# A change to a kernel

A Trainium2 kernel in Tile. Each change is traced through the code before it is run; then its result is given, and at the end why.

## The inputs

From the reference program:

~~~python
D_MODEL = 1024
BATCH = 1
SEQ = 512
DEPTH = 2
N_MIXERS = 2
N_ATTN_LAYERS = (DEPTH + 1) // 2
N_MLSTM_LAYERS = DEPTH // 2
DIL_CONFIGS = ((128, 1), (512, 4), (2048, 16))
N_GROUPS = len(DIL_CONFIGS)
ATTN_HEADS = 8
ATTN_HEAD_DIM = 128
ATTN_WIDTH = ATTN_HEADS * ATTN_HEAD_DIM
ATTN_IN_WIDTH = N_GROUPS * 3 * ATTN_WIDTH
ROT_DIM = ATTN_HEAD_DIM // 4
ROPE_THETA = 500000.0
BLOCK = 128
MLSTM_HEADS = 8
MLSTM_QK_DIM = D_MODEL // 2 // MLSTM_HEADS
MLSTM_V_DIM = D_MODEL // MLSTM_HEADS
QK_WIDTH = MLSTM_HEADS * MLSTM_QK_DIM
MLSTM_IN_WIDTH = 2 * QK_WIDTH + 2 * D_MODEL + 2 * MLSTM_HEADS
MLSTM_CHUNK = 64
CONV_WIDTH = 4
D_FF = -(-8 * D_MODEL // (3 * 256)) * 256
RMS_EPS = 1e-6
kernel_name = 'hybrid_dilated_attn_mlstm'
_drawn_inputs = setup_inputs
def setup_inputs(seed: int = 0) -> dict:
    key = jax.random.key(seed)
    ks = jax.random.split(key, 20)
    def dense(k, shape, fan_in):
        return jax.random.normal(k, shape, jnp.float32) * (fan_in ** -0.5)
    def gain(k, shape):
        return 1.0 + 0.05 * jax.random.normal(k, shape, jnp.float32)
    x = jax.random.normal(ks[0], (BATCH, SEQ, D_MODEL), jnp.float32)
    offset = jax.random.randint(ks[1], (BATCH, 1), 0, 4096, dtype=jnp.int32)
    positions = offset + jnp.arange(SEQ, dtype=jnp.int32)[None, :]
    return {
        'x': x,
        'positions': positions,
        'attn_norm': gain(ks[2], (N_ATTN_LAYERS, D_MODEL)),
        'attn_w_in': dense(ks[3], (N_ATTN_LAYERS, D_MODEL, ATTN_IN_WIDTH), D_MODEL),
        'attn_w_out': dense(ks[4], (N_ATTN_LAYERS, ATTN_WIDTH, D_MODEL), ATTN_WIDTH),
        'mlstm_norm': gain(ks[5], (N_MLSTM_LAYERS, D_MODEL)),
        'mlstm_w_in': dense(ks[6], (N_MLSTM_LAYERS, D_MODEL, MLSTM_IN_WIDTH), D_MODEL),
        'mlstm_conv_w': dense(ks[7], (N_MLSTM_LAYERS, CONV_WIDTH, 2 * QK_WIDTH), CONV_WIDTH),
        'mlstm_conv_b': 0.02 * jax.random.normal(ks[8], (N_MLSTM_LAYERS, 2 * QK_WIDTH), jnp.float32),
        'mlstm_ig_bias': 0.1 * jax.random.normal(ks[9], (N_MLSTM_LAYERS, MLSTM_HEADS), jnp.float32),
        'mlstm_fg_bias': 3.0 + 0.1 * jax.random.normal(ks[10], (N_MLSTM_LAYERS, MLSTM_HEADS), jnp.float32),
        'mlstm_head_gain': gain(ks[11], (N_MLSTM_LAYERS, D_MODEL)),
        'mlstm_w_out': dense(ks[12], (N_MLSTM_LAYERS, D_MODEL, D_MODEL), D_MODEL),
        'ffn_norm': gain(ks[13], (DEPTH, D_MODEL)),
        'ffn_w_in': dense(ks[14], (DEPTH, D_MODEL, 2 * D_FF), D_MODEL),
        'ffn_w_out': dense(ks[15], (DEPTH, D_FF, D_MODEL), D_FF),
        'final_norm': gain(ks[16], (D_MODEL,)),
    }
def setup_inputs(seed=0):
    import zlib
    import numpy as np
    out = dict(_drawn_inputs(seed))
    spreads = {}
    factors = {'attn_norm': 2.711,
     'mlstm_conv_b': 4.767,
     'mlstm_ig_bias': 200.0,
     'mlstm_fg_bias': 32.08,
     'mlstm_head_gain': 5.13}
    for name, (base, spread) in spreads.items():
        noise = np.random.default_rng([zlib.crc32(name.encode()), seed]).standard_normal(out[name].shape)
        drawn = base * np.exp(spread * noise) if base else spread * noise
        out[name] = jnp.asarray(drawn.astype(out[name].dtype))
    for name, factor in factors.items():
        out[name] = (out[name] * factor).astype(out[name].dtype)
    return out
~~~

## The kernel

This version passes the check below. Parts that the changes do not touch are left out, as marked.

~~~python
import itertools
import math
from contextlib import ExitStack
import numpy as np
import concourse.bass as bass
import concourse.tile as tile
from concourse import mybir
from concourse._compat import with_exitstack
F32 = mybir.dt.float32
F32R = mybir.dt.float32r
I32 = mybir.dt.int32
AF = mybir.ActivationFunctionType
ALU = mybir.AluOpType
AX = mybir.AxisListType
P = 128
SEQ = 512
D = 1024
KC = D // P
TB = SEQ // P
HEADS = 8
D_FF = 2816
FC = D_FF // P
EPS = 1e-6
NEG = -1e30
QK_SCALE = 128.0 ** -0.5
TWO_PI = 2.0 * math.pi
ROUND = 1.5 * 2.0 ** 23
# ... lines 28 to 30 left out
PT_BUFS = 4
W_BUFS = 3
SPLITS = [(0, 0), (0, 1), (1, 0)]
K_ID, K_MA, K_M2, K_GA, K_GB, K_MC, K_MB, K_INV, K_SGN, K_END = (
    0, 128, 384, 512, 640, 768, 772, 776, 777, 778)
def shape_constants():
# ... lines 37 to 49 left out
    c[:, K_INV] = np.tile(inv, 8)
    c[:, K_SGN] = np.where(np.arange(P) % 32 < 16, -1.0, 1.0)
    return c
@with_exitstack
def tile_hybrid_dilated_attn_mlstm(
# ... lines 55 to 57 left out
):
# ... lines 59 to 61 left out
    def pool(stack, name, **kw):
        return stack.enter_context(tc.tile_pool(name=name, bufs=1, **kw))
# ... lines 64 to 66 left out
    ps = pool(ctx, "psum", space=bass.MemoryType.PSUM)
    def tap(name, ap):
        if dbg is not None and name in dbg:
            nc.sync.dma_start(dbg[name], ap.bitcast(F32) if ap.dtype == F32R else ap)
    cst = cp.tile([P, K_END], F32, name="cst")
# ... lines 72 to 77 left out
    attn_rows = cp.tile([KC, P], F32, name="attn_rows")
    nc.scalar.dma_start(attn_rows, attn_norm.rearrange("a (r p) -> (a r) p", p=P))
    ones = cp.tile([P, P], F32, name="ones")
    nc.vector.memset(ones, 1.0)
    warm = cp.tile([P, 1], F32, name="warm")
    nc.scalar.activation(warm, ones[:, 0:1], AF.Sin)
    cols = cp.tile([P, 80], F32, name="cols")
    rows = cp.tile([80 - KC, P], F32, name="rows")
    row_of = {"attn": 0}
    def load_rows():
        r0 = KC
        nc.gpsimd.dma_start(cst[:, P:], consts[:, P:])
        for key, src in (
            ("mlstm", mlstm_norm[0:1]), ("ffn", ffn_norm), ("head", mlstm_head_gain[0:1]),
            ("convb", mlstm_conv_b[0:1]), ("convw", mlstm_conv_w[0]),
        ):
            flat = src.rearrange("a (r p) -> (a r) p", p=P)
            n = flat.shape[0]
            row_of[key] = r0
            nc.gpsimd.dma_start(rows[r0 - KC:r0 - KC + n, :], flat)
            r0 += n
    def transpose_rows():
        tp = ps.tile([P, 512], F32, tag="t", name="rowsT", bufs=1)
        nc.tensor.transpose(tp[:, :80 - KC], rows, ident[:80 - KC, :80 - KC])
        nc.vector.tensor_copy(cols[:, KC:], tp[:, :80 - KC])
    def col(key, i):
        return cols[:, row_of[key] + i:row_of[key] + i + 1]
    later = []
    tick = [0]
    order = itertools.count()
    def defer(n, fn):
        later.append((tick[0] + n, next(order), fn))
    def advance():
        tick[0] += 1
        run_deferred(lambda t: t <= tick[0])
    def run_deferred(due=lambda t: True):
        while True:
            ready = sorted((e for e in later if due(e[0])), key=lambda e: e[:2])
            if not ready:
                return
            later.remove(ready[0])
            ready[0][2]()
    def acc_tile(name):
        return ps.tile([P, 512], F32, tag="acc", name=name, bufs=3)
    def rsqrt_newton(tp_pool, v, n, name, y=None):
        if y is None:
            y = tp_pool.tile([P, n], F32, tag="rs_y%d" % n, name=name + "_y", bufs=2)
        a = tp_pool.tile([P, n], F32, tag="rs_a%d" % n, name=name + "_a", bufs=2)
        nc.vector.tensor_single_scalar(a.bitcast(I32), v.bitcast(I32), 1, op=ALU.arith_shift_right)
        nc.vector.tensor_scalar(y.bitcast(I32), a.bitcast(I32), -1, 0x5F3759DF, op0=ALU.mult, op1=ALU.add)
        for _ in range(3):
            nc.vector.scalar_tensor_tensor(a, y, -0.5, y, op0=ALU.mult, op1=ALU.mult)
            nc.vector.tensor_tensor(a, a, v, op=ALU.mult)
            nc.vector.scalar_tensor_tensor(y, a, 1.5, y, op0=ALU.add, op1=ALU.mult)
        return y
    def load_chunk(src, shape, name):
        n = int(np.prod(shape[1:]))
        view = lambda t: t[:, :n].rearrange("p (a b) -> p a b", a=shape[1])
        raw = wp.tile([P, 1024], F32, tag="wraw", name=name + "_w", bufs=W_BUFS)
        if isinstance(src, list):
            w = n // shape[1] // len(src)
            for i, s in enumerate(src):
                nc.sync.dma_start(view(raw)[:, :, i * w:(i + 1) * w], s)
        else:
            nc.sync.dma_start(view(raw), src)
        return raw, n, view, name
    def split_chunk(chunk):
        raw, n, view, name = chunk
        hi = wp.tile([P, 1024], F32R, tag="whi", name=name + "_h", bufs=W_BUFS)
        lo = wp.tile([P, 1024], F32R, tag="wlo", name=name + "_l", bufs=W_BUFS)
        nc.scalar.activation(hi[:, :n], raw[:, :n], AF.Copy)
        nc.vector.tensor_tensor(lo[:, :n], raw[:, :n], hi[:, :n].bitcast(F32), op=ALU.subtract)
        return view(hi), view(lo)
    def split_weights(src, shape, name):
        return split_chunk(load_chunk(src, shape, name))
    def weight_chunk(w2d, ch, c0, n, name):
        rows = slice(ch * 4 * P, (ch * 4 + n) * P)
        if isinstance(w2d, list):
            src = [w[rows, c:c + P].rearrange("(k p) n -> p k n", p=P) for w, c in w2d]
        else:
            src = w2d[rows, c0:c0 + 256].rearrange("(k p) n -> p k n", p=P)
        return load_chunk(src, [P, n, 256], name)
    def split_act(hi, lo, src, gain):
        if gain is None:
            nc.scalar.activation(hi, src, AF.Copy)
            nc.vector.tensor_tensor(lo, src, hi.bitcast(F32), op=ALU.subtract)
        else:
            nc.scalar.activation(hi, src, AF.Copy, scale=gain)
            nc.vector.scalar_tensor_tensor(lo, src, gain, hi.bitcast(F32), op0=ALU.mult, op1=ALU.subtract)
    def x_tiles(name):
        hi = [xp.tile([P, SEQ], F32R, tag="xh%d" % k, name="%s_h%d" % (name, k)) for k in range(KC)]
        lo = [xp.tile([P, SEQ], F32R, tag="xl%d" % k, name="%s_l%d" % (name, k)) for k in range(KC)]
        return hi, lo
    def project(pairs, w2d, c0, nk, evac, name, hook=None, ready=()):
        hi, lo = pairs
        acc = [acc_tile("%s_%d" % (name, m)) for m in range(2)]
        for ch in range((nk + 3) // 4):
            n = min(4, nk - 4 * ch)
            whl = ready[ch] if ready else split_chunk(weight_chunk(w2d, ch, c0, n, "%s_k%d" % (name, ch)))
            for m in range(2):
                for k in range(n):
                    kk = 4 * ch + k
                    for a, b in SPLITS:
                        nc.tensor.matmul(
                            acc[m], whl[a][:, k, m * P:(m + 1) * P], (hi, lo)[b][kk],
                            start=(kk == 0 and (a, b) == SPLITS[0]),
                            stop=(kk == nk - 1 and (a, b) == SPLITS[-1]))
                if 4 * ch + n == nk:
                    if hook is not None and m == 0:
                        hook()
                    evac(m, acc[m])
            advance()
    def project_tokens(pairs, w2d, c0, evac, name, tok=lambda t, tb: t[:, tb * P:(tb + 1) * P]):
        acc = [acc_tile("%s_%d" % (name, m)) for m in range(2)]
        for ch in range(KC // 4):
            whl = split_chunk(weight_chunk(w2d, ch, c0, 4, "%s_k%d" % (name, ch)))
            for m in range(2):
                for i in range(2):
                    for k in range(4):
                        kk = ch * 4 + k
                        for a, b in SPLITS:
                            nc.tensor.matmul(
                                acc[m][:, i * 256:(i + 1) * 256],
                                tok(pairs[a][kk], 2 * m + i), whl[b][:, k, :],
                                start=(kk == 0 and i == 0 and (a, b) == SPLITS[0]),
                                stop=(kk == KC - 1 and (a, b) == SPLITS[-1]),
                                skip_group_check=True)
                if ch == KC // 4 - 1:
                    evac(m, acc[m])
            advance()
    def transpose_into(dst_ps, i, src, n=P):
        nc.tensor.transpose(dst_ps[:, i * n:(i + 1) * n], src, ident)
    def inverse_rms(v, name, box=None):
        r = npl.tile([P, TB], F32, tag="rtok", name=name + "r", bufs=2)
        rbc = npl.tile([P, SEQ], F32, tag="rbc", name=name + "rbc")
        parts = {}
        def finish():
            nc.vector.tensor_scalar(v, v, 1.0 / D, EPS, op0=ALU.mult, op1=ALU.add)
            rsqrt_newton(npl, v, TB, name + "r", r)
            dg = parts["dg"] = npl.tile([P, SEQ], F32, tag="ssum", name=name + "dg")
            for tb in range(TB):
                nc.vector.tensor_scalar(dg[:, tb * P:(tb + 1) * P], ident, r[:, tb:tb + 1], None, op0=ALU.mult)
        def hook():
            bp = ps.tile([P, 512], F32, tag="t", name=name + "bc", bufs=1)
            nc.tensor.matmul(bp, ones, parts["dg"], start=True, stop=True)
            nc.vector.tensor_copy(rbc, bp)
        if box is None:
            finish()
        else:
            box["finish"] = finish
        return rbc, r, hook
    w_in = attn_w_in[0]
    hp = pool(ctx, "h")
    npl = pool(ctx, "norm")
    h = [hp.tile([P, SEQ], F32, name="h%d" % k) for k in range(KC)]
    with ExitStack() as actx:
        ap = pool(actx, "attn")
        first_w = []
        def tok_tile(name):
            return ap.tile([P, 2, SEQ], F32, tag="qk", name=name, bufs=8)
        xt = {}
        for hf in range(2):
# ... lines 240 to 244 left out
            first_w.append(weight_chunk(w_in, hf, 0, 4, "first%d" % hf))
        pair = x_tiles("xa")
        banks = [("s", 2), ("o", 2), ("s", 2), ("o", 2), ("t", 1), ("acc", 3), ("s", 2), ("o", 2)]
        xps = {}
        def x_in(k):
            tag, bufs = banks[k]
            tp = xps[k] = ps.tile([P, 512], F32, tag=tag, name="xT%d" % k, bufs=bufs)
            for tb in range(TB):
                transpose_into(tp, tb, xt[k // 4, tb // 2][:, tb % 2, (k % 4) * P:(k % 4 + 1) * P])
            if k == 0:
                tp0 = ps.tile([P, 512], F32, tag="t", name="arT", bufs=1)
                nc.tensor.transpose(tp0[:, :KC], attn_rows, ident[:KC, :KC])
                nc.vector.tensor_copy(cols[:, :KC], tp0[:, :KC])
            split_act(pair[0][k], pair[1][k], tp, col("attn", k))
        def x_keep(k):
            nc.vector.tensor_copy(h[k], xps[k])
# ... lines 261 to 274 left out
        ss = ap.tile([P, 2, TB], F32, name="x_ss")
        for hf in range(2):
            for tb in range(TB):
                sq = npl.tile([P, SEQ], F32, tag="sq", name="x_sq", bufs=2)
                nc.scalar.activation(sq, xt[hf, tb // 2][:, tb % 2, :], AF.Square, accum_out=ss[:, hf, tb:tb + 1])
        v = npl.tile([P, TB], F32, tag="rs_v4", name="xv", bufs=2)
        nc.vector.tensor_tensor(v, ss[:, 0], ss[:, 1], op=ALU.add)
        rbc, rtok, bc_hook = inverse_rms(v, "x")
        rdil = ap.tile([P, TB], F32, name="rdil")
        def dilated_rstd():
            ex = ap.tile([P, TB, 4], F32, name="rdil_ex")
            nc.vector.tensor_tensor(ex, rtok.unsqueeze(2).to_broadcast([P, TB, 4]),
                                    cst[:, K_MC:K_MC + 4].unsqueeze(1).to_broadcast([P, TB, 4]), op=ALU.mult)
            tp = ps.tile([P, 512], F32, tag="t", name="rdil_ps", bufs=1)
            nc.tensor.matmul(tp[:, :16], cst[:, K_GA:K_GA + P], ex.rearrange("p b c -> p (b c)"),
                             start=True, stop=True)
            ex2 = ap.tile([P, 4, TB], F32, name="rdil_ex2")
            nc.vector.tensor_tensor(ex2, tp[:, :16].rearrange("p (b c) -> p c b", b=TB),
                                    cst[:, K_MB:K_MB + 4].unsqueeze(1).to_broadcast([P, 4, TB]), op=ALU.mult)
            nc.vector.tensor_reduce(rdil, ex2, axis=AX.X, op=ALU.add)
        defer(5, transpose_rows)
        defer(5, dilated_rstd)
        R = 32
        cosn = ap.tile([R, SEQ], F32, name="cosn")
        sinn = ap.tile([R, SEQ], F32, name="sinn")
        cosp = ap.tile([R, SEQ], F32, name="cosp")
        sinp = ap.tile([R, SEQ], F32, name="sinp")
        def permuted(t):
            return t.rearrange("p (j c) -> p c j", c=4)
        def grouped(t):
            return t.rearrange("p (c j) -> p c j", c=4)
        posi = ap.tile([R, SEQ], I32, tag="rt", name="posi", bufs=2)
        nc.gpsimd.dma_start(posi, positions[0:1, :].to_broadcast([R, SEQ]))
        load_rows()
        def rope_tables():
            ang = ap.tile([R, SEQ], F32, tag="p0", name="ang", bufs=2)
            nc.vector.tensor_copy(ang, posi)
            nc.vector.tensor_scalar(ang, ang, cst[:R, K_INV:K_INV + 1], None, op0=ALU.mult)
            n = ap.tile([R, SEQ], F32, tag="p0", name="turns", bufs=2)
# ... lines 314 to 328 left out
        def rotate(t, cos, sin):
            sh = ap.tile([R, 2, SEQ], F32, tag="rt", name="rot", bufs=2)
            nc.vector.stream_shuffle(sh, t[:R], shift)
            cb = cos.unsqueeze(1).to_broadcast([R, 2, SEQ])
            sb = sin.unsqueeze(1).to_broadcast([R, 2, SEQ])
            nc.gpsimd.tensor_tensor(t[:R], t[:R], cb, op=ALU.mult)
            nc.vector.tensor_tensor(sh, sh, sb, op=ALU.mult)
            nc.vector.tensor_tensor(t[:R], t[:R], sh, op=ALU.add)
        o_heads = [ap.tile([P, SEQ], F32, name="oT%d" % k) for k in range(HEADS)]
        def attention_pair(pr):
            nm = "a%d" % pr
            mx = ap.tile([P, 3, 2, 4], F32, tag="mx", name=nm + "mx", bufs=2)
            own = ap.tile([P, 2, 2, 2, 4], F32, tag="own", name=nm + "own", bufs=2)
            oth = ap.tile([P, 2, 2, 2, 4], F32, tag="oth", name=nm + "oth", bufs=2)
            p0, p12, pts, vt = {}, {}, {}, []
            def scores(g, i, q, k):
                if g == 0:
                    p0[i] = ap.tile([P, 7, P], F32, tag="p0", name="%sp0_%d" % (nm, i), bufs=2)
                    for b2 in range(2):
                        sp = ps.tile([P, 512], F32, tag="s", name="%ss0" % nm, bufs=2)
# ... lines 349 to 360 left out
                else:
                    if g == 1:
                        p12[i] = ap.tile([P, 8, P], F32, tag="p12", name="%sp12_%d" % (nm, i), bufs=2)
                    sp = ps.tile([P, 512], F32, tag="s", name="%ss%d" % (nm, g), bufs=2)
# ... lines 365 to 370 left out
            def exponentials():
                nc.vector.tensor_copy(own[:, 0, 0], mx[:, 0])
                nc.vector.tensor_tensor(own[:, 0, 1], mx[:, 1], mx[:, 2], op=ALU.max)
                nb = ap.tile([P, 2, 2, 4], F32, tag="nb", name=nm + "nb", bufs=2)
                nc.vector.tensor_scalar(nb, own[:, 0], -QK_SCALE, None, op0=ALU.mult)
                dn = ap.tile([P, 2, 2, 4], F32, tag="dn", name=nm + "dn", bufs=2)
# ... lines 377 to 388 left out
            def exchange(o):
# ... lines 390 to 392 left out
                ex = ap.tile([P, 2, 2, 4, 4], F32, tag="ex", name=nm + "ex", bufs=2)
# ... lines 394 to 398 left out
                xps = ps.tile([P, 512], F32, tag="t", name=nm + "xps", bufs=1)
                nc.tensor.matmul(xps[:, :64], perm, ex.rearrange("p s i b c -> p (s i b c)"), start=True, stop=True)
                ex2 = ap.tile([P, 4, 4, 4], F32, tag="ex2", name=nm + "ex2", bufs=2)
# ... lines 402 to 406 left out
            def weigh():
                exchange(0)
                exchange(1)
                cf = ap.tile([P, 16], F32, tag="cf", name=nm + "cf", bufs=2)
                ee = ap.tile([P, 2, 16], F32, tag="ee", name=nm + "ee", bufs=2)
# ... lines 412 to 431 left out
            def transposes(i):
                pts[i] = []
                for src, n0, n1 in ((p0[i], 0, 4), (p0[i], 4, 7), (p12[i], 0, 4), (p12[i], 4, 8)):
                    tp = ps.tile([P, 512], F32, tag="s", name=nm + "pT", bufs=2)
                    for j in range(n0, n1):
                        transpose_into(tp, j - n0, src[:, j, :])
                    t = ap.tile([P, 512], F32, tag="pt", name=nm + "pTs", bufs=PT_BUFS)
                    w = (n1 - n0) * P
                    nc.scalar.activation(t[:, :w], tp[:, :w], AF.Copy)
                    pts[i].append(t)
            def values(i):
                pt = pts[i]
                hs = slice(i * P, (i + 1) * P)
                op = ps.tile([P, 512], F32, tag="o", name=nm + "o", bufs=2)
# ... lines 446 to 458 left out
            for g in range(3):
                base = g * 3 * D + pr * 256
                qk = []
                for part in range(2):
                    t = tok_tile("%sg%d_%s" % (nm, g, "qk"[part]))
                    def evac(m, acc, t=t, g=g):
                        if g == 0:
                            nc.vector.tensor_tensor(t[:, m, :], acc, rbc, op=ALU.mult)
                        else:
                            nc.vector.tensor_tensor(grouped(t[:, m, :]), permuted(acc), permuted(rbc), op=ALU.mult)
# ... lines 469 to 475 left out
                if pr == 0 and g == 0:
                    tap("q00", qk[0][:, 0, :])
                for i in range(2):
                    defer(2, lambda g=g, i=i, qk=qk: scores(g, i, *qk))
            defer(2, exponentials)
            late = 0 if pr == HEADS // 2 - 1 else 1
            defer(4 + late, weigh)
            defer(5 + late, lambda: transposes(0))
            defer(6 + late, lambda: values(0))
            defer(6 + late, lambda: transposes(1))
            defer(7 + late, lambda: values(1))
            for g in range(3):
                v = ap.tile([P, TB, 256], F32, tag="v", name="%sv%d" % (nm, g), bufs=4)
                vt.append(v)
                def evac_v(m, acc, v=v, g=g):
                    for i in range(2):
                        tb = 2 * m + i
                        nc.scalar.activation(v[:, tb, :], acc[:, i * 256:(i + 1) * 256], AF.Copy,
                                             scale=(rdil if g else rtok)[:, tb:tb + 1])
                kw = dict(tok=lambda t, c: permuted(t)[:, c, :]) if g else {}
                project_tokens(pair, w_in, g * 3 * D + 2 * D + pr * 256, evac_v, "%sg%dv" % (nm, g), **kw)
        for pr in range(HEADS // 2):
            attention_pair(pr)
        pair = x_tiles("ao")
        for k in range(HEADS - 2):
            split_act(pair[0][k], pair[1][k], o_heads[k], None)
        run_deferred()
        tap("o0", o_heads[0])
        for k in range(HEADS - 2, HEADS):
            split_act(pair[0][k], pair[1][k], o_heads[k], None)
    def add_to_h(c):
        def evac(m, acc):
            nc.vector.tensor_tensor(h[2 * c + m], acc, h[2 * c + m], op=ALU.add)
        return evac
    def out_project(pairs, w2d, nk, name):
        for c in range(KC // 2):
            project(pairs, w2d, c * 256, nk, add_to_h(c), "%s%d" % (name, c))
    out_project(pair, attn_w_out[0], KC, "awo")
    tap("h1", h[0])
    def norm(key, k0, name):
        pair = x_tiles(name)
        ssum = npl.tile([P, SEQ], F32, tag="ssum", name=name + "ssum")
        for k in range(KC):
            split_act(pair[0][k], pair[1][k], h[k], col(key, k0 + k))
            if k == 0:
                nc.scalar.activation(ssum, h[k], AF.Square)
            else:
                sq = npl.tile([P, SEQ], F32, tag="sq", name=name + "sq", bufs=2)
                nc.scalar.activation(sq, h[k], AF.Square)
                nc.vector.tensor_tensor(ssum, ssum, sq, op=ALU.add)
        v = npl.tile([P, TB], F32, tag="rs_v4", name=name + "v", bufs=2)
        box = {}
        def sums():
            sp = ps.tile([P, 512], F32, tag="t", name=name + "ss", bufs=1)
            for tb in range(TB):
                nc.tensor.matmul(sp[:, tb:tb + 1], ssum[:, tb * P:(tb + 1) * P], ones[:, 0:1],
                                 start=True, stop=True)
            nc.vector.tensor_copy(v, sp[:, :TB])
            box["finish"]()
        rbc, r, hook = inverse_rms(v, name, box)
        defer(1, sums)
        return pair, rbc, r, hook
    def ffn_in(layer, fp, pair, rbc, hook):
        wi = ffn_w_in[layer]
        ah = [fp.tile([P, SEQ], F32R, name="f%dah%d" % (layer, j)) for j in range(FC)]
        al = [fp.tile([P, SEQ], F32R, name="f%dal%d" % (layer, j)) for j in range(FC)]
        for j in range(FC):
            nm = "f%dj%d" % (layer, j)
            box = {}
            def evac(m, acc, j=j, nm=nm, box=box):
                t = fp.tile([P, SEQ], F32, tag="gu%d" % m, name=nm + "gu", bufs=2)
                nc.vector.tensor_tensor(t, acc, rbc, op=ALU.mult)
                if m == 0:
                    nc.scalar.activation(t, t, AF.Silu)
                    box["g"] = t
                else:
                    nc.gpsimd.tensor_tensor(t, t, box["g"], op=ALU.mult)
                    split_act(ah[j], al[j], t, None)
            project(pair, [(wi, j * P), (wi, D_FF + j * P)], 0, KC, evac, nm, hook=None if j else hook)
        return ah, al
    pair, rbc, _, hook = norm("ffn", 0, "n1")
    with ExitStack() as fctx:
        fp = pool(fctx, "ffn0")
        a = ffn_in(0, fp, pair, rbc, hook)
        tap("rbc1", rbc)
        out_project(a, ffn_w_out[0], FC, "fo")
    tap("h2", h[0])
    pair, rbc, rtok, hook = norm("mlstm", 0, "n2")
    w_in2 = mlstm_w_in[0]
    with ExitStack() as mctx:
        mp = pool(mctx, "mlstm")
        H = HEADS
        blk = lambda t: t.rearrange("p (b s) -> p b s", b=TB)
        FB = 32 * (TB - 1) + H
        def y_tile(k, name):
            return mp.tile([P, SEQ], F32, tag="my%d" % k, name=name)
        qk = [mp.tile([P, SEQ], F32, name="mqk%d" % k) for k in range(KC)]
        pre = [mp.tile([P, SEQ + 3], F32, name="pre%d" % i) for i in range(2)]
        for t in pre:
            nc.gpsimd.memset(t[:, 0:3], 0.0)
        def project_qk(c, hook=None):
            def evac(m, acc):
                nc.vector.tensor_tensor(pre[m][:, 3:], acc, rbc, op=ALU.mult)
            project(pair, w_in2, c * 256, KC, evac, "mqk%d" % c, hook=hook)
        def convolve(c):
            for m in range(2):
                j = 2 * c + m
                u = mp.tile([P, SEQ], F32, tag="conv", name="conv%d" % j, bufs=2)
                nc.vector.tensor_scalar(u, pre[m][:, 0:SEQ], col("convw", j), None, op0=ALU.mult)
                for w in range(1, 4):
                    nc.vector.scalar_tensor_tensor(u, pre[m][:, w:w + SEQ], col("convw", w * KC + j), u,
                                                   op0=ALU.mult, op1=ALU.add)
                nc.scalar.activation(qk[j], u, AF.Silu, bias=col("convb", j))
        graw = mp.tile([P, KC, 2 * H], F32, name="graw")
        nc.scalar.dma_start(graw, w_in2[:, 3 * D:3 * D + 2 * H].rearrange("(k p) n -> p k n", p=P))
        bias2 = mp.tile([H, 2], F32, name="gbias")
        nc.scalar.dma_start(bias2[:, 0:1], mlstm_ig_bias.rearrange("o h -> h o"))
        nc.scalar.dma_start(bias2[:, 1:2], mlstm_fg_bias.rearrange("o h -> h o"))
        sel = mp.tile([32 + H, H, P], F32R, name="sel")
        nc.gpsimd.memset(sel.bitcast(F32), 0.0)
        for p_ in (0, 32):
            s = slice(p_, p_ + H)
            nc.vector.tensor_copy(sel[s], ident[s, s].unsqueeze(2).to_broadcast([H, H, P]))
        gacc = acc_tile("gates")
        def gates():
            gh = wp.tile([P, KC, P], F32R, tag="whi", name="gates_h", bufs=W_BUFS)
            nc.gpsimd.memset(gh.bitcast(F32), 0.0)
            for o in range(2):
                s = slice(32 * o, 32 * o + H)
                w = graw[:, :, o * H:(o + 1) * H]
                nc.scalar.activation(gh[:, :, s], w, AF.Copy)
                nc.vector.tensor_tensor(gh[:, :, 64 + 32 * o:64 + 32 * o + H], w, gh[:, :, s].bitcast(F32),
                                        op=ALU.subtract)
            for k in range(KC):
                for b_ in range(2):
                    nc.tensor.matmul(gacc, gh[:, k, :], pair[b_][k], start=(k == 0 and b_ == 0),
                                     stop=(k == KC - 1 and b_ == 1))
        defer(1, gates)
        fblk = mp.tile([FB, P], F32, name="fblk")
        eblk = mp.tile([FB, P], F32, name="eblk")
        zblk = mp.tile([FB, P], F32, name="zblk")
        z2blk = mp.tile([FB, P], F32, name="z2blk")
        nc.gpsimd.memset(fblk, 0.0)
        keep, carry, ig, lf, t0, bl, mt = (y_tile(7 - i, "row%d" % i)[:H] for i in range(7))
        nc.gpsimd.memset(keep, 1.0)
        nc.gpsimd.memset(blk(keep)[:, :, 0:1], 0.0)
        nc.gpsimd.memset(carry, 0.0)
        mneg = mp.tile([32 + H, SEQ], F32R, name="mneg")
        nc.gpsimd.memset(mneg.bitcast(F32), 0.0)
        project_qk(0, hook)
        ve = nc.vector
        for t_, p_ in ((lf, 32), (t0, 96)):
            ve.tensor_tensor(t_, gacc[p_:p_ + H, :], rbc[p_:p_ + H, :], op=ALU.mult)
        for b in range(TB):
            ve.scalar_tensor_tensor(fblk[32 * b:32 * b + H], blk(lf)[:, b], bias2[:, 1:2], blk(t0)[:, b],
                                    op0=ALU.add, op1=ALU.add)
        ve.scalar_tensor_tensor(eblk, fblk, -1.0, fblk, op0=ALU.mult, op1=ALU.min)
        nc.scalar.activation(eblk, eblk, AF.Exp)
        for t_, p_ in ((ig, 0), (t0, 64)):
            ve.tensor_tensor(t_, gacc[p_:p_ + H, :], rbc[p_:p_ + H, :], op=ALU.mult)
        ve.scalar_tensor_tensor(ig, ig, bias2[:, 0:1], t0, op0=ALU.add, op1=ALU.add)
        ve.tensor_scalar(zblk, eblk, 2.0, None, op0=ALU.add)
        ve.reciprocal(zblk, zblk)
        ve.tensor_tensor(zblk, zblk, eblk, op=ALU.mult)
        ve.tensor_tensor(z2blk, zblk, zblk, op=ALU.mult)
        ve.tensor_scalar(eblk, z2blk, -2.0 / 17, -2.0 / 15, op0=ALU.mult, op1=ALU.add)
        ve.tensor_tensor(eblk, eblk, z2blk, op=ALU.mult)
        for c in (13, 11, 9, 7, 5, 3):
            ve.scalar_tensor_tensor(eblk, eblk, -2.0 / c, z2blk, op0=ALU.add, op1=ALU.mult)
        ve.scalar_tensor_tensor(eblk, eblk, -2.0, zblk, op0=ALU.add, op1=ALU.mult)
        for b in range(TB):
            s = slice(32 * b, 32 * b + H)
            ve.scalar_tensor_tensor(blk(lf)[:, b], fblk[s], 0.0, eblk[s], op0=ALU.min, op1=ALU.add)
        tap("lf", lf)
        ve.tensor_tensor_scan(bl, keep, lf, 0.0, op0=ALU.mult, op1=ALU.add)
        ve.tensor_tensor(ig, ig, bl, op=ALU.subtract)
        ve.tensor_copy(blk(carry)[:, 1:, 0:1], blk(bl)[:, :TB - 1, P - 1:P])
        ve.tensor_tensor_scan(mt, carry, ig, 0.0, op0=ALU.add, op1=ALU.max)
        ve.tensor_scalar(mneg[:H], mt, -1.0, None, op0=ALU.mult)
        ve.scalar_tensor_tensor(mneg[32:32 + H], mt, -1.0, mneg[:H].bitcast(F32), op0=ALU.mult, op1=ALU.subtract)
        emn = lf
        ve.tensor_tensor(emn, mt, bl, op=ALU.add)
        tap("mm", emn)
        nc.scalar.activation(emn, emn, AF.Exp, scale=-1.0)
        npair = TB * (TB + 1) // 2
        brow = mp.tile([H, npair, P], F32, name="brow")
        bcol = mp.tile([P, npair + TB, H], F32, name="bcol")
        pidx = {}
        i = 0
        for kb in range(TB):
            for qb in range(kb, TB):
                pidx[kb, qb] = i
                if qb == kb:
                    nc.gpsimd.tensor_copy(brow[:, i], ig[:, kb * P:(kb + 1) * P])
                else:
                    nc.gpsimd.tensor_scalar(brow[:, i], brow[:, i - 1], bl[:, qb * P - 1:qb * P], None, op0=ALU.add)
                i += 1
        def exponents():
            tp = ps.tile([P, 512], F32, tag="t", name="bT", bufs=1)
            for i in range(npair):
                nc.tensor.transpose(tp[:, i * H:(i + 1) * H], brow[:, i], ident[:H, :H])
            for b in range(TB):
                i = npair + b
                nc.tensor.transpose(tp[:, i * H:(i + 1) * H], emn[:, b * P:(b + 1) * P], ident[:H, :H])
            nc.vector.tensor_copy(bcol.rearrange("p a b -> p (a b)"), tp[:, :(npair + TB) * H])
        convolve(0)
        for c in range(1, KC // 2):
            project_qk(c)
            convolve(c)
        tap("mq0", qk[0])
        stacks = {}
        def stack(p):
            ql = mp.tile([P, SEQ], F32R, tag="ql", name="ql%d" % p, bufs=2)
            for i in range(2):
                own, oth = slice(i * 64, i * 64 + 64), slice(64 - i * 64, 128 - i * 64)
                q, k = qk[p][own], qk[4 + p][own]
                ks = mp.tile([P, SEQ], F32R, tag="ks%d" % i, name="ks%d_%d" % (p, i), bufs=2)
                qs = mp.tile([P, SEQ], F32R, tag="qs%d" % i, name="qs%d_%d" % (p, i), bufs=2)
                nc.scalar.activation(ks[own], k, AF.Copy)
                nc.vector.tensor_tensor(ks[oth], k, ks[own].bitcast(F32), op=ALU.subtract)
                nc.scalar.activation(qs[own], q, AF.Copy)
                nc.scalar.activation(qs[oth], q, AF.Copy)
                nc.vector.tensor_tensor(ql[own], q, qs[own].bitcast(F32), op=ALU.subtract)
                stacks[2 * p + i] = (ks, qs, ks[own], ql[own])
        vaug = mp.tile([P, TB, H, P + 1], F32, name="vaug")
        for tb in range(TB):
            nc.gpsimd.memset(vaug[:, tb, :, P:P + 1], 1.0)
        y = [None] * H
        sms, nums, yts = {}, {}, {}
        def weights(hh):
            nm = "m%d" % hh
            ks, qs, khi, qlo = stacks[hh]
            nb = ps.tile([P, 512], F32, tag="t", name=nm + "nb", bufs=1)
            nc.tensor.matmul(nb, sel[:, hh, :], mneg, start=True, stop=True)
            tmp = mp.tile([P, TB, P], F32, tag="dtmp", name=nm + "d", bufs=2)
            nc.vector.tensor_tensor(tmp, blk(nb), mask_causal_t.unsqueeze(1).to_broadcast([P, TB, P]), op=ALU.add)
            sm = []
            for kb in range(TB):
                w = SEQ - kb * P
                e = mp.tile([P, w], F32, tag="e%d" % kb, name=nm + "e", bufs=2)
                bias = lambda qb: bcol[:, pidx[kb, qb], hh:hh + 1]
                nc.scalar.activation(e[:, :P], tmp[:, kb, :], AF.Exp, bias=bias(kb))
                for qb in range(kb + 1, TB):
                    o = (qb - kb) * P
                    nc.scalar.activation(e[:, o:o + P], nb[:, qb * P:(qb + 1) * P], AF.Exp, bias=bias(qb))
                sp = ps.tile([P, 512], F32, tag="s", name=nm + "s", bufs=2)
                nc.tensor.matmul(sp[:, :w], ks[:, kb * P:(kb + 1) * P], qs[:, kb * P:], start=True, stop=False)
                nc.tensor.matmul(sp[:, :w], khi[:, kb * P:(kb + 1) * P], qlo[:, kb * P:], start=False, stop=True)
                nc.vector.scalar_tensor_tensor(e, sp[:, :w], 0.125, e, op0=ALU.mult, op1=ALU.mult)
                sm.append(e)
            sms[hh] = sm
        def numerators(hh):
            nm = "m%d" % hh
            sm = sms[hh]
            num = [ps.tile([P, 512], F32, tag="o", name=nm + "num", bufs=2) for _ in range(2)]
            nv = lambda qb: num[qb // 2][:, (qb % 2) * 256:(qb % 2) * 256 + P + 1]
            for qb in range(TB):
                for kb in range(qb + 1):
                    o = (qb - kb) * P
                    nc.tensor.matmul(nv(qb), sm[kb][:, o:o + P], vaug[:, kb, hh, :],
                                     start=(kb == 0), stop=(kb == qb))
            rr = mp.tile([P, TB], F32, tag="rr", name=nm + "rr", bufs=2)
            aa = mp.tile([P, TB], F32, tag="aa", name=nm + "aa", bufs=2)
            s2 = mp.tile([P, TB], F32, tag="s2", name=nm + "s2", bufs=2)
            for t in range(2):
                den = num[t].rearrange("p (a b) -> p a b", a=2)[:, :, P]
                nc.vector.tensor_copy(rr[:, 2 * t:2 * t + 2], den)
            nc.vector.scalar_tensor_tensor(aa, rr, -1.0, rr, op0=ALU.mult, op1=ALU.max)
            nc.vector.tensor_tensor(aa, aa, bcol[:, npair:, hh], op=ALU.max)
            nc.vector.reciprocal(rr, aa)
            for qb in range(TB):
                junk = mp.tile([P, P], F32, tag="junk", name=nm + "j", bufs=2)
                nc.scalar.activation(junk, nv(qb)[:, :P], AF.Square, scale=rr[:, qb:qb + 1],
                                     accum_out=s2[:, qb:qb + 1])
            nc.vector.tensor_scalar(s2, s2, 1.0 / P, EPS, op0=ALU.mult, op1=ALU.add)
            rq = rsqrt_newton(mp, s2, TB, nm + "rq")
            nc.vector.tensor_tensor(rr, rr, rq, op=ALU.mult)
            yt = mp.tile([P, SEQ], F32, tag="yt", name=nm + "yt", bufs=2)
            for qb in range(TB):
                nc.vector.tensor_scalar(yt[:, qb * P:(qb + 1) * P], nv(qb)[:, :P], rr[:, qb:qb + 1], None,
                                        op0=ALU.mult)
            yts[hh] = yt
        def outputs(hh):
            tp = ps.tile([P, 512], F32, tag="t", name="m%dyT" % hh, bufs=1)
            for qb in range(TB):
                transpose_into(tp, qb, yts[hh][:, qb * P:(qb + 1) * P])
            y[hh] = y_tile(hh, "y%d" % hh)
            nc.scalar.activation(y[hh], tp, AF.Copy)
        exponents()
        stack(0)
        for hh, at in enumerate((0, 1, 3, 5, 6, 8, 9, 11)):
            if hh % 2 == 0 and hh:
                defer(at - 2, lambda hh=hh: stack(hh // 2))
            defer(at, lambda hh=hh: weights(hh))
            defer(at + 3, lambda hh=hh: numerators(hh))
            defer(at + 4, lambda hh=hh: outputs(hh))
        for pr in range(H // 2):
            def evac_v(m, acc, pr=pr):
                for i in range(2):
                    tb = 2 * m + i
                    nc.scalar.activation(
                        vaug[:, tb, 2 * pr:2 * pr + 2, 0:P],
                        acc[:, i * 256:(i + 1) * 256].rearrange("p (h d) -> p h d", h=2),
                        AF.Copy, scale=rtok[:, tb:tb + 1])
            project_tokens(pair, w_in2, D + pr * 256, evac_v, "mv%d" % pr)
        ypair = x_tiles("yo")
        hg = mp.tile([P, H], F32, name="halfgain")
        nc.vector.tensor_scalar(hg, cols[:, row_of["head"]:row_of["head"] + H], 0.5, None, op0=ALU.mult)
        for c in range(KC // 2):
            def evac(m, acc, c=c):
                j = 2 * c + m
                t = mp.tile([P, SEQ], F32, tag="conv", name="og%d" % j, bufs=2)
                nc.vector.tensor_tensor(t, acc, rbc, op=ALU.mult)
                nc.scalar.activation(t, t, AF.Tanh, scale=0.5)
                nc.vector.scalar_tensor_tensor(y[j], t, 1.0, y[j], op0=ALU.add, op1=ALU.mult)
            project(pair, w_in2, 2 * D + c * 256, KC, evac, "mo%d" % c)
        run_deferred()
        tap("y0", y[0])
        for j in range(H):
            split_act(ypair[0][j], ypair[1][j], y[j], hg[:, j:j + 1])
    out_project(ypair, mlstm_w_out[0], KC, "mwo")
    tap("h3", h[0])
    pair, rbc, _, hook = norm("ffn", KC, "n3")
    with ExitStack() as fctx:
        fp = pool(fctx, "ffn1")
        gbc = fp.tile([P, D], F32, name="gbc")
        nc.gpsimd.dma_start(gbc, final_norm.unsqueeze(0).to_broadcast([P, D]))
        a = ffn_in(1, fp, pair, rbc, hook)
        ht = [[None, None] for _ in range(TB)]
        for tb in range(TB):
            for n in range(2):
                i = tb * 2 + n
                tp = ps.tile([P, 512], F32, tag="t", name="hT%d" % i, bufs=1)
                for k in range(4):
                    transpose_into(tp, k, h[4 * n + k][:, tb * P:(tb + 1) * P])
                t = xp.tile([P, SEQ], F32, tag="xh%d" % i, name="ht%d" % i)
                nc.scalar.activation(t, tp, AF.Copy)
                ht[tb][n] = t
        wo = ffn_w_out[1]
        NCH = FC // 2
        fss = fp.tile([P, TB, 3], F32, name="fss")
        nc.gpsimd.memset(fss, 0.0)
        tail = 3
        for n in range(2):
            acc = ([acc_tile("fin%d" % i) for i in range(3)] + [ps.tile([P, 512], F32, tag="t", name="fin3", bufs=1)]
                   if n == 0 else
                   [ps.tile([P, 512], F32, tag=tg, name="fin4", bufs=2) for tg in ("s", "s", "o", "o")]
# ... lines 823 to 826 left out
            def mm(whl, ch, i, tb, cs):
                for k in range(2):
                    kk = 2 * ch + k
                    for a_, b_ in SPLITS:
                        nc.tensor.matmul(acc[i][:, cs], a[a_][kk][:, tb * P:(tb + 1) * P], whl[b_][:, k, cs],
                                         start=(kk == 0 and (a_, b_) == SPLITS[0]),
                                         stop=(kk == FC - 1 and (a_, b_) == SPLITS[-1]))
            def load(ch):
                src = wo[ch * 2 * P:(ch + 1) * 2 * P, n * 512:(n + 1) * 512].rearrange("(k p) n -> p k n", p=P)
                return split_weights(src, [P, 2, 512], "fw%d_%d" % (n, ch))
            for ch in range(NCH - tail):
                whl = load(ch)
# ... lines 839 to 841 left out
            for at, tb, cs in tiles:
                for i in range(tail):
                    mm(last[i], NCH - tail + i, at, tb, cs)
                t = ht[tb][n][:, cs]
                nc.vector.tensor_tensor(t, acc[at][:, cs], t, op=ALU.add)
                junk = npl.tile([P, SEQ], F32, tag="sq", name="fsq", bufs=2)
                part = n + (cs.start > 0)
                nc.scalar.activation(junk[:, cs], t, AF.Square, accum_out=fss[:, tb, part:part + 1])
                nc.gpsimd.tensor_tensor(t, t, gbc[:, n * 512 + cs.start:n * 512 + cs.stop], op=ALU.mult)
                if n == 1 and cs.stop == 512:
                    v = npl.tile([P, 1], F32, tag="rs_v1", name="fv%d" % tb, bufs=2)
# ... lines 853 to 855 left out
                    t0, t1 = ht[tb]
                    nc.scalar.activation(t0, t0, AF.Copy, scale=r)
                    nc.scalar.dma_start(out[tb * P:(tb + 1) * P, 0:512], t0)
                    nc.vector.tensor_scalar(t1, t1, r, None, op0=ALU.mult)
                    nc.sync.dma_start(out[tb * P:(tb + 1) * P, 512:1024], t1)
_INS = ['x', 'positions', 'attn_norm', 'attn_w_in', 'attn_w_out', 'mlstm_norm', 'mlstm_w_in',
        'mlstm_conv_w', 'mlstm_conv_b', 'mlstm_ig_bias', 'mlstm_fg_bias', 'mlstm_head_gain',
        'mlstm_w_out', 'ffn_norm', 'ffn_w_in', 'ffn_w_out', 'final_norm']
def kernel(**inputs):
# ... lines 865 to 870 left out
    for name, a in feed:
        arrays[f"in_{name}_dram"] = a
        args.append(nc.dram_tensor(f"in_{name}_dram", a.shape, mybir.dt.from_np(a.dtype), kind="ExternalInput").ap())
    args.append(nc.dram_tensor("out_0_dram", (1, SEQ, D), F32, kind="ExternalOutput").ap())
    with _tile.TileContext(nc) as tc:
        tile_hybrid_dilated_attn_mlstm(tc, *args)
    r = _run(nc, [arrays], core_ids=[0])
    return r.results[0]["out_0_dram"]
~~~

## The check

Each version is built for the chip and then run in the instruction-level simulator with its race detector on. The run must end, and the outputs must be finite and agree with the reference within bounds. A version can fail by a data race, a semaphore race, a deadlock, NaN or inf, wrong values, a read of memory that it has not written, or a refusal by the build. The simulator fills memory that was never written with NaN and refuses most reads of bytes that still belong to an earlier tile. Tile gives a tile its slot at its first write; tiles of one tag take their slots in the order in which the code first writes them, while other ready work may be reordered; a deadlock over slots is found when the kernel is built.

## Change 1, to the kernel above

~~~diff
--- before.py
+++ after.py
@@ -586,6 +586,18 @@
                     nc.vector.scalar_tensor_tensor(u, pre[m][:, w:w + SEQ], col("convw", w * KC + j), u,
                                                    op0=ALU.mult, op1=ALU.add)
                 nc.scalar.activation(qk[j], u, AF.Silu, bias=col("convb", j))
+        vaug = mp.tile([P, TB, H, P + 1], F32, name="vaug")
+        for tb in range(TB):
+            nc.gpsimd.memset(vaug[:, tb, :, P:P + 1], 1.0)
+        def project_v(pr):
+            def evac(m, acc):
+                for i in range(2):
+                    tb = 2 * m + i
+                    nc.scalar.activation(
+                        vaug[:, tb, 2 * pr:2 * pr + 2, 0:P],
+                        acc[:, i * 256:(i + 1) * 256].rearrange("p (h d) -> p h d", h=2),
+                        AF.Copy, scale=rtok[:, tb:tb + 1])
+            project_tokens(pair, w_in2, D + pr * 256, evac, "mv%d" % pr)
         graw = mp.tile([P, KC, 2 * H], F32, name="graw")
         nc.scalar.dma_start(graw, w_in2[:, 3 * D:3 * D + 2 * H].rearrange("(k p) n -> p k n", p=P))
         bias2 = mp.tile([H, 2], F32, name="gbias")
@@ -610,7 +622,6 @@
                 for b_ in range(2):
                     nc.tensor.matmul(gacc, gh[:, k, :], pair[b_][k], start=(k == 0 and b_ == 0),
                                      stop=(k == KC - 1 and b_ == 1))
-        defer(1, gates)
         fblk = mp.tile([FB, P], F32, name="fblk")
         eblk = mp.tile([FB, P], F32, name="eblk")
         zblk = mp.tile([FB, P], F32, name="zblk")
@@ -622,7 +633,10 @@
         nc.gpsimd.memset(carry, 0.0)
         mneg = mp.tile([32 + H, SEQ], F32R, name="mneg")
         nc.gpsimd.memset(mneg.bitcast(F32), 0.0)
-        project_qk(0, hook)
+        base = tick[0]
+        project_v(0)
+        gates()
+        hook()
         ve = nc.vector
         for t_, p_ in ((lf, 32), (t0, 96)):
             ve.tensor_tensor(t_, gacc[p_:p_ + H, :], rbc[p_:p_ + H, :], op=ALU.mult)
@@ -666,9 +680,9 @@
             for qb in range(kb, TB):
                 pidx[kb, qb] = i
                 if qb == kb:
-                    nc.gpsimd.tensor_copy(brow[:, i], ig[:, kb * P:(kb + 1) * P])
+                    ve.tensor_copy(brow[:, i], ig[:, kb * P:(kb + 1) * P])
                 else:
-                    nc.gpsimd.tensor_scalar(brow[:, i], brow[:, i - 1], bl[:, qb * P - 1:qb * P], None, op0=ALU.add)
+                    ve.tensor_scalar(brow[:, i], brow[:, i - 1], bl[:, qb * P - 1:qb * P], None, op0=ALU.add)
                 i += 1
         def exponents():
             tp = ps.tile([P, 512], F32, tag="t", name="bT", bufs=1)
@@ -678,11 +692,7 @@
                 i = npair + b
                 nc.tensor.transpose(tp[:, i * H:(i + 1) * H], emn[:, b * P:(b + 1) * P], ident[:H, :H])
             nc.vector.tensor_copy(bcol.rearrange("p a b -> p (a b)"), tp[:, :(npair + TB) * H])
-        convolve(0)
-        for c in range(1, KC // 2):
-            project_qk(c)
-            convolve(c)
-        tap("mq0", qk[0])
+        project_v(1)
         stacks = {}
         def stack(p):
             ql = mp.tile([P, SEQ], F32R, tag="ql", name="ql%d" % p, bufs=2)
@@ -697,9 +707,6 @@
                 nc.scalar.activation(qs[oth], q, AF.Copy)
                 nc.vector.tensor_tensor(ql[own], q, qs[own].bitcast(F32), op=ALU.subtract)
                 stacks[2 * p + i] = (ks, qs, ks[own], ql[own])
-        vaug = mp.tile([P, TB, H, P + 1], F32, name="vaug")
-        for tb in range(TB):
-            nc.gpsimd.memset(vaug[:, tb, :, P:P + 1], 1.0)
         y = [None] * H
         sms, nums, yts = {}, {}, {}
         def weights(hh):
@@ -761,23 +768,21 @@
                 transpose_into(tp, qb, yts[hh][:, qb * P:(qb + 1) * P])
             y[hh] = y_tile(hh, "y%d" % hh)
             nc.scalar.activation(y[hh], tp, AF.Copy)
-        exponents()
-        stack(0)
-        for hh, at in enumerate((0, 1, 3, 5, 6, 8, 9, 11)):
-            if hh % 2 == 0 and hh:
-                defer(at - 2, lambda hh=hh: stack(hh // 2))
-            defer(at, lambda hh=hh: weights(hh))
-            defer(at + 3, lambda hh=hh: numerators(hh))
-            defer(at + 4, lambda hh=hh: outputs(hh))
-        for pr in range(H // 2):
-            def evac_v(m, acc, pr=pr):
-                for i in range(2):
-                    tb = 2 * m + i
-                    nc.scalar.activation(
-                        vaug[:, tb, 2 * pr:2 * pr + 2, 0:P],
-                        acc[:, i * 256:(i + 1) * 256].rearrange("p (h d) -> p h d", h=2),
-                        AF.Copy, scale=rtok[:, tb:tb + 1])
-            project_tokens(pair, w_in2, D + pr * 256, evac_v, "mv%d" % pr)
+        def at_tick(t, fn):
+            defer(base + t - tick[0], fn)
+        at_tick(8, exponents)
+        for p, t in enumerate((9, 11, 14, 17)):
+            at_tick(t, lambda p=p: stack(p))
+        for hh, t in enumerate((9, 10, 12, 13, 15, 16, 18, 19)):
+            at_tick(t, lambda hh=hh: weights(hh))
+            at_tick(t + 3, lambda hh=hh: numerators(hh))
+            at_tick(t + 4, lambda hh=hh: outputs(hh))
+        for c in (0, 2, 1, 3):
+            project_qk(c)
+            convolve(c)
+        tap("mq0", qk[0])
+        project_v(2)
+        project_v(3)
         ypair = x_tiles("yo")
         hg = mp.tile([P, H], F32, name="halfgain")
         nc.vector.tensor_scalar(hg, cols[:, row_of["head"]:row_of["head"] + H], 0.5, None, op0=ALU.mult)
~~~

### Trace

1. The hunks in order.
- Hunk 1: the `vaug` tile, its ones-column memsets and a new `project_v(pr)` move up before `graw`. Touches the acc tag, `vaug`, `rtok`.
- Hunk 2: drops `defer(1, gates)`.
- Hunk 3: `project_qk(0, hook)` becomes `base = tick[0]`, `project_v(0)`, `gates()`, `hook()`. Touches acc, whi, t, `gacc`, `rbc`.
- Hunk 4: the `brow` copies and adds move from GpSimd to `ve`.
- Hunk 5: the convolve loop leaves; `project_v(1)` stands there.
- Hunk 6: drops the old `vaug` lines.
- Hunk 7: `exponents`, `stack`, `weights`, `numerators`, `outputs` are placed by `at_tick`; QK projections run in the order 0, 2, 1, 3, then `project_v(2)` and `project_v(3)`.

2. Is `rtok` written before `project_v(0)` reads it? `norm("mlstm", ...)` ends with `defer(1, sums)`. No project call lies between it and `base = tick[0]`, so `sums` is due at base+1. `project_tokens` has `KC // 4` = 2 chunks with `advance()` after each. The advance after chunk 0 runs `sums`, which writes `v` and calls `box["finish"]()`; that runs `rsqrt_newton(npl, v, TB, name + "r", r)`. The evacuations come only under `if ch == KC // 4 - 1`, in chunk 1. Both therefore follow the write of `r`. The name `rtok` is bound by the n2 norm and not rebound inside this section.

3. `gates()` and `hook()` called directly: `gh` is the third whi tile after `mv0_k0_h` and `mv0_k1_h`, with `W_BUFS` = 3. `graw` was loaded above. `hook` reads `parts["dg"]`, created by `finish` at base+1, and writes `rbc` before the `lf`/`t0` lines read `rbc[p_:p_ + H, :]`. Its `bp` takes the single t slot after `sums` has copied out its `sp`.

4. Can the acc tag deadlock, since `gacc = acc_tile("gates")` is called before the mv0 tiles? The slot comes at first write: mv0_0, mv0_1, then gates, which fills three slots. mv1_0 and mv1_1 need the mv0 slots, freed by scalar evacuations that depend only on mv0 matmuls and `rtok`. The first QK accumulator needs the slot of `gacc`, freed by the four vector reads traced before `project_v(1)`. Each wait points backwards in the code, so there is no cycle.

5. Hunk 4: `ve.tensor_copy(brow[:, i], ig[...])` and `ve.tensor_scalar(..., bl[:, qb * P - 1:qb * P], None, op0=ALU.add)` have SBUF operands on partitions 0-7, and a [8, 1] fp32 pointer scalar. The Trainium skill on VectorE allows a [P, 1] scalar at its own dtype. All operands start in quadrant 0, so the two-quadrant hang it describes does not arise. Each add reads `brow[:, i - 1]` written by the previous vector instruction; the skill warns that program order alone does not make that safe, but Tile tracks this read-after-write and emits the wait. For kb=0, i=0 copies and 1..3 add columns 127, 255, 383; the last, kb=3, copies i=9. These are the same values as before.

6. Tick table, relative to base. v0: 1, 2; v1: 3, 4; `at_tick` is called at 4. `defer(base + t - tick[0], fn)` adds `tick[0]` back, so each entry is due exactly at base+t. qk0: 5, 6; qk2: 7, 8; qk1: 9, 10; qk3: 11, 12; v2: 13, 14; v3: 15, 16; mo0: 17, 18; mo1: 19, 20; mo2: 21, 22; mo3: 23, 24.

7. `exponents` at 8 runs in the last advance of qk2. `brow` and `emn` were traced before `project_v(1)`. `bcol` is first read in `weights(0)` at 9.

8. Does `stack(p)` find its `qk`? It reads `qk[p]` and `qk[4 + p]`, with `j = 2 * c + m`.
- stack(0) at 9 needs qk0 and qk4. convolve(0) follows tick 6 and convolve(2) follows tick 8; tick 9 falls inside qk1, after both.
- stack(1) at 11 needs qk1 and qk5, written by the same two.
- stack(2) at 14 needs qk2 and qk6: convolve(1) after 10, convolve(3) after 12.
- stack(3) at 17 needs qk3 and qk7, both done.
At tick 9, `stack(0)` was queued before `weights(0)`, and the sort on `e[:2]` keeps that order.

9. Double-buffered tags. The e tiles: `weights(2)` at 12 needs the slots of head 0, whose last reader `numerators(0)` is also due at 12. Head 0 was queued first, so its order number is lower and it is traced first. The same holds at 13 (1, 3), 15 (2, 4), 16 (3, 5), 18 (4, 6) and 19 (5, 7). ks, qs and ql: stack(2) at 14 follows weights(0) and (1) at 9 and 10; stack(3) at 17 follows weights(2) and (3) at 12 and 13. yt: each head is read one tick later by `outputs`, so numerators(2) at 15 comes after outputs(0) at 13.

10. `vaug` readers: `numerators(0)` at 12 follows v0; heads 2 and 3 at 15 and 16 follow v1 at 4; heads 4 and 5 at 18 and 19 follow v2 at 14; heads 6 and 7 at 21 and 22 follow v3 at 16. Columns 0:P come from `project_v` and column P from the memset, so each read byte has been written. `P + 1` columns were allocated before too, so no space is added.

11. Tags my: `y_tile(hh)` is first written in `outputs`, from 13. The row tiles there (mt, bl, t0, emn, ig, carry, keep) have their last reads by `exponents` at 8.

12. Is `y[j]` present for the output gate? Its evacuations sit in chunk 1, between the two advances of each project. mo0 after 17 needs y0 (13), y1 (14). mo1 after 19 needs y2 (16), y3 (17). mo2 after 21 needs y4 (19), y5 (20). mo3 after 23 needs y6 (22), y7 (23). The last is exact: the advance after chunk 0 of mo3 makes tick 23 and runs `outputs(7)` before chunk 1 evacuates. A missing y would be `None`; none is.

13. The `pre` and `conv` tiles are indexed by `c` and `m` only, and each convolve is traced right after its projection, so the order 0, 2, 1, 3 mixes no data. Tile orders the rewrite of `pre` after its readers.

14. Weighing: nothing found reads early, changes a value or closes a cycle. `inverse_rms` and `norm` are printed where they matter here. The riskiest new access is `y[7]` in mo3, closed by `at_tick(t + 4, lambda hh=hh: outputs(hh))` with t = 19, due at 23 just before that evacuation. The forecast is a pass, with the remaining doubt on scheduling of slots.

Verdict before the run: it passes the check (chance of passing: 92 in 100).

### Result

The version passed the check.

## Why change 1 passed

A near version read memory that it had not written, or went out of bounds:

~~~text
RuntimeError: Attempt to read data for sbuf tensor mqk4_6990 (id: 832) accessed memory that's potentially conflicting with
  - f0ah4_4585 (line 543, id: 511)
~~~

From that version to this one:

~~~diff
--- before.py
+++ after.py
@@ -143,7 +143,4 @@
         return raw, n, view, name
     def split_chunk(chunk):
-        with tc.high_priority(offset=100):
-            return split_chunk_(chunk)
-    def split_chunk_(chunk):
         raw, n, view, name = chunk
         hi = wp.tile([P, 1024], F32R, tag="whi", name=name + "_h", bufs=W_BUFS)
@@ -775,5 +772,5 @@
             defer(base + t - tick[0], fn)
         at_tick(8, exponents)
-        for p, t in enumerate((8, 11, 14, 17)):
+        for p, t in enumerate((9, 11, 14, 17)):
             at_tick(t, lambda p=p: stack(p))
         for hh, t in enumerate((9, 10, 12, 13, 15, 16, 18, 19)):
~~~

The deciding spot is the distance between the projections that make `qk` and the call that reads it. `project` calls `advance()` after each chunk, inside the call, while `convolve(c)` is traced only after `project_qk(c)` returns. With `base` as tick 0, `project_qk(0)` covers ticks 5 and 6 and `project_qk(2)` covers 7 and 8. `convolve(2)`, which writes `qk[4]` and `qk[5]`, therefore comes after tick 8. `stack(0)` reads `qk[0]` and `qk[4 + p]`, so tick 9, in the first chunk of `project_qk(1)`, is the earliest safe one.

The near version had `enumerate((8, 11, 14, 17))`. There `stack(0)` ran in the last advance of `project_qk(2)`, before `convolve(2)` was traced. Tile orders a read after writes traced earlier, so nothing made this read wait for the later write. The message names exactly that tile: the read of `mqk4` met bytes of `f0ah4`, from the closed `ffn0` pool. The passing line `enumerate((9, 11, 14, 17))` moves the read past the write. The other difference, the `tc.high_priority(offset=100)` in `split_chunk`, covers only the weight splits and touches no `qk` tile. The rule comes from the code's order, and the refusal from the message.

The other stacks have room: `stack(1)` at 11 uses the same two projections, and `stack(2)` at 14 follows `convolve(3)`, traced after tick 12.

The trace in hindsight. The forecast was right. Step 8 decided it: "convolve(2) follows tick 8; tick 9 falls inside qk1, after both", which is the margin of one tick that the near version lost. The recount agrees for the tick table, the ten `brow` entries, the acc slots, the stack and weights reuse, and `outputs(7)` at 23 ahead of the last evacuation of mo3 in its second chunk. Step 14 named `y[7]` as the riskiest access; the near run shows that `qk[4]` had just as little room. The result settles the doubt over slot scheduling for this build in the simulator; a run on a chip is not run.

To carry over. When work is deferred by tick counts, check whether the tick fires inside the producing call, ahead of a step traced only after that call returns, for each tile the deferred function reads.
